# A change to a kernel

A Trainium2 kernel in Tile. Each change is traced through the code before it is run; then its result is given, and at the end why.

## The inputs

From the reference program:

~~~python
D_MODEL = 2048
BATCH = 1
SEQ = 256
DEPTH = 1
GRID_W = 64
MEM_LEN = 256
Q_BLOCK = 128
ROPE_THETA = 10000.0
A_HEADS = 8
A_KV_HEADS = 2
A_GROUP = A_HEADS // A_KV_HEADS
A_HEAD_DIM = 128
A_WIDTH = A_HEADS * A_HEAD_DIM
B_HEADS = 8
B_Q_RANK = 512
B_KV_RANK = 512
B_NOPE = 128
B_ROPE = 64
B_V = 128
B_WIDTH = B_HEADS * B_V
MIX_WIDTH = A_WIDTH + B_WIDTH
COLS_QA = A_HEADS * A_HEAD_DIM
COLS_KA = A_KV_HEADS * A_HEAD_DIM
COLS_VA = A_KV_HEADS * A_HEAD_DIM
COLS_CQ = B_Q_RANK
COLS_CKV = B_KV_RANK
COLS_KR = B_ROPE
IN_COLS = COLS_QA + COLS_KA + COLS_VA + COLS_CQ + COLS_CKV + COLS_KR
SPLITS = (COLS_QA,
          COLS_QA + COLS_KA,
          COLS_QA + COLS_KA + COLS_VA,
          COLS_QA + COLS_KA + COLS_VA + COLS_CQ,
          COLS_QA + COLS_KA + COLS_VA + COLS_CQ + COLS_CKV)
MEM_HEADS = 4
MEM_HEAD_DIM = 128
MEM_WIDTH = MEM_HEADS * MEM_HEAD_DIM
D_FF = 4 * D_MODEL
ALPHA = (2.0 * DEPTH) ** 0.25
BETA = (8.0 * DEPTH) ** -0.25
LN_EPS = 1e-5
def setup_inputs(seed: int = 0) -> dict:
    key = jax.random.key(seed)
    ks = jax.random.split(key, 24)
    f32 = jnp.float32
    def w(k, fan_in, fan_out, scale=1.0):
        return jax.random.normal(k, (DEPTH, fan_in, fan_out), f32) * (fan_in ** -0.5) * scale
    def gain(k, n):
        return 1.0 + 0.02 * jax.random.normal(k, (DEPTH, n), f32)
    def bias(k, n):
        return 0.02 * jax.random.normal(k, (DEPTH, n), f32)
    return {
        "x": jax.random.normal(ks[0], (BATCH, SEQ, D_MODEL), f32),
        "mem": jax.random.normal(ks[1], (BATCH, MEM_LEN, D_MODEL), f32),
        "w_in": w(ks[2], D_MODEL, IN_COLS),
        "g_qa": gain(ks[3], A_HEAD_DIM),
        "g_ka": gain(ks[4], A_HEAD_DIM),
        "g_cq": gain(ks[5], B_Q_RANK),
        "w_uq": w(ks[6], B_Q_RANK, B_HEADS * (B_NOPE + B_ROPE)),
        "g_ckv": gain(ks[7], B_KV_RANK),
        "w_ukv": w(ks[8], B_KV_RANK, B_HEADS * (B_NOPE + B_V)),
        "w_out": w(ks[9], MIX_WIDTH, D_MODEL, BETA),
        "ln1_g": gain(ks[10], D_MODEL),
        "ln1_b": bias(ks[11], D_MODEL),
        "mem_ln_g": gain(ks[12], D_MODEL),
        "mem_ln_b": bias(ks[13], D_MODEL),
        "w_q_mem": w(ks[14], D_MODEL, MEM_WIDTH),
        "w_kv_mem": w(ks[15], D_MODEL, 2 * MEM_WIDTH),
        "w_o_mem": w(ks[16], MEM_WIDTH, D_MODEL, BETA),
        "ln2_g": gain(ks[17], D_MODEL),
        "ln2_b": bias(ks[18], D_MODEL),
        "w_mlp_in": w(ks[19], D_MODEL, D_FF, BETA),
        "w_mlp_out": w(ks[20], D_FF, D_MODEL, BETA),
        "ln3_g": gain(ks[21], D_MODEL),
        "ln3_b": bias(ks[22], D_MODEL),
    }
def setup_inputs(seed=0):
    import zlib
    import numpy as np
    out = dict(_drawn_inputs(seed))
    spreads = {}
    factors = {'g_qa': 8.0,
     'g_ka': 8.0,
     'g_cq': 8.0,
     'g_ckv': 8.0,
     'ln1_g': 2.848,
     'ln1_b': 2.895,
     'mem_ln_g': 8.0,
     'mem_ln_b': 26.151,
     'ln2_g': 7.607,
     'ln2_b': 7.651,
     'ln3_g': 7.657,
     'ln3_b': 7.822}
    for name, (base, spread) in spreads.items():
        noise = np.random.default_rng([zlib.crc32(name.encode()), seed]).standard_normal(out[name].shape)
        drawn = base * np.exp(spread * noise) if base else spread * noise
        out[name] = __import__('jax').numpy.asarray(drawn.astype(out[name].dtype))
    for name, factor in factors.items():
        out[name] = (out[name] * factor).astype(out[name].dtype)
    return out
~~~

## The kernel

This version passes the check below.

~~~python
from collections import deque
from contextlib import ExitStack
import numpy as np
import concourse.bass as bass
import concourse.tile as tile
from concourse import mybir
from concourse.masks import make_identity
from concourse._compat import with_exitstack
F32 = mybir.dt.float32
F32R = mybir.dt.float32r
BF16 = mybir.dt.bfloat16
AF = mybir.ActivationFunctionType
ALU = mybir.AluOpType
AX = mybir.AxisListType
P = 128
S = 256
D = 2048
KT = D // P
NB = S // P
DFF = 4 * D
HA, KVA, DH = 8, 2, 128
HB, ROPE = 8, 64
HM = 4
RANK = 512
ALPHA = 2.0 ** 0.25
LN_EPS = 1e-5
RMS_EPS = 1e-6
SC_A = float(DH) ** -0.5
SC_B = float(DH + ROPE) ** -0.5
CH = 16
NCH = DFF // P // CH
@with_exitstack
def encoder_kernel(ctx: ExitStack, tc: tile.TileContext, t, out):
    nc = tc.nc
    const = ctx.enter_context(tc.tile_pool(name="const", bufs=1))
    big = ctx.enter_context(tc.tile_pool(name="big", bufs=3))
    rawp = ctx.enter_context(tc.tile_pool(name="rawp", bufs=3))
    wsp = ctx.enter_context(tc.tile_pool(name="wsp", bufs=4))
    midp = ctx.enter_context(tc.tile_pool(name="midp", bufs=1))
    resp = ctx.enter_context(tc.tile_pool(name="resp", bufs=2))
    tmp = ctx.enter_context(tc.tile_pool(name="tmp", bufs=7))
    ptp = ctx.enter_context(tc.tile_pool(name="ptp", bufs=2))
    small = ctx.enter_context(tc.tile_pool(name="small", bufs=6))
    psA = ctx.enter_context(tc.tile_pool(name="psA", bufs=4, space=bass.MemoryType.PSUM))
    psT = ctx.enter_context(tc.tile_pool(name="psT", bufs=4, space=bass.MemoryType.PSUM))
    ident = const.tile([P, P], F32, name="ident")
    make_identity(nc, ident)
    mhalf = const.tile([P, 8], F32, name="mhalf")
    nc.gpsimd.memset(mhalf, -0.5)
    def f(ap):
        return ap.bitcast(F32)
    def acc_tile():
        return psA.tile([P, 512], F32, tag="acc", name="acc")
    def att_tile():
        return psT.tile([P, 512], F32, tag="att", name="att")
    def tmp_tile():
        return tmp.tile([P, 512], F32, tag="tmp", name="tmp")
    def raw_tile():
        return rawp.tile([P, 2048], F32, tag="raw", name="raw")
    def pin(ins, pinned):
        return tc.keep_in_program_order(ins) if pinned else ins
    def split(hi, lo, src, scale=None, pinned=False):
        if scale is None:
            pin(nc.scalar.activation(hi, src, AF.Copy), pinned)
            return pin(nc.vector.tensor_tensor(out=lo, in0=src, in1=f(hi), op=ALU.subtract), pinned)
        else:
            nc.scalar.activation(hi, src, AF.Copy, scale=scale)
            nc.vector.scalar_tensor_tensor(
                out=lo, in0=src, scalar=scale, in1=f(hi), op0=ALU.mult, op1=ALU.subtract)
    def rsqrt(src, n, scale, eps):
        v = small.tile([P, 8], F32, tag="rs_v", name="rs_v")
        nc.vector.tensor_scalar(out=v[:, :n], in0=src, scalar1=scale, scalar2=eps,
                                op0=ALU.mult, op1=ALU.add)
        r = small.tile([P, 8], F32, tag="rs_r", name="rs_r")
        nc.gpsimd.tensor_tensor(out=r[:, :n], in0=v[:, :n], in1=mhalf[:, :n], op=ALU.pow)
        return r[:, :n]
    side = deque()
    def pump(n=1):
        for _ in range(n):
            if side:
                side.popleft()()
    ones = const.tile([P, P], BF16, name="ones")
    nc.vector.memset(ones, 1.0)
    def busy(n):
        ps = acc_tile()
        for _ in range(n):
            tc.keep_in_program_order(
                nc.tensor.matmul(ps, ones, ones[:, None, :].broadcast_to([P, 4, P]),
                                 start=True, stop=True))
    busy(8)
    class Stream:
        def __init__(self, ap, fine=0, beside=1):
            self.ap, self.n, self.fine, self.beside, self.pinned = ap, 0, fine, beside, False
        def next(self, hi=None, lo=None):
            u, h = divmod(self.n, 2)
            size = self.ap.shape[2]
            w = size // 2
            if h == 0:
                self.raw = raw_tile()
            g = w // 2 if u < self.fine else w
            if u < self.fine:
                for i, o in enumerate(range(h * w, h * w + w, g)):
                    self.before(4 * u + 2 * h + i)
                    nc.sync.dma_start(self.raw[:, o:o + g], self.ap[u][:, o:o + g])
            elif h == 0:
                nc.sync.dma_start(self.raw[:, :size], self.ap[u])
            self.n += 1
            if hi is None:
                hi = wsp.tile([P, 1024], F32R, tag="w_hi", name="w_hi")
                lo = wsp.tile([P, 1024], F32R, tag="w_lo", name="w_lo")
            for o in range(0, w, g):
                split(hi[:, o:o + g], lo[:, o:o + g], self.raw[:, h * w + o:h * w + o + g],
                      pinned=self.pinned)
            pump(self.beside)
            return hi[:, :w], lo[:, :w]
    def mm3(ps, ah, al, bh, bl, start, stop):
        nc.tensor.matmul(ps, ah, bh, start=start, stop=False)
        nc.tensor.matmul(ps, ah, bl, start=False, stop=False)
        nc.tensor.matmul(ps, al, bh, start=False, stop=stop)
    def proj_tokens(stream, xt, nk, cols, before=None, by_block=None, wide=None, tiles=None):
        ps = [(tiles or acc_tile)() for _ in range(NB + bool(by_block))]
        parts, k = [], 0
        while k < nk:
            if before is not None:
                before(k)
            hi, lo = stream.next() if wide is None else wide(k)
            kk = hi.shape[1] // cols
            hi = hi.rearrange("p (k c) -> p k c", c=cols)
            lo = lo.rearrange("p (k c) -> p k c", c=cols)
            parts.append([(k + j, hi[:, j, :], lo[:, j, :]) for j in range(kk)])
            k += kk
            if not by_block:
                tokens_mm(ps, xt, parts.pop(), nk, 0, cols, range(NB))
        if by_block:
            half = cols // 2
            pieces = [(0, 0, cols, ps[0]), (1, 0, half, ps[1]), (1, half, half, ps[2])]
            for b, c, w, p_ in pieces:
                for part in parts:
                    tokens_mm({b: p_}, xt, part, nk, c, w, [b])
        else:
            pieces = [(b, 0, cols, ps[b]) for b in range(NB)]
        return pieces if by_block is not None else ps
    def tokens_mm(ps, xt, part, nk, c, w, blocks):
        for k, hi, lo in part:
            for b in blocks:
                o = b * P
                mm3(ps[b][:, :w], xt[:, k, o:o + P], xt[:, k, S + o:S + o + P],
                    hi[:, c:c + w], lo[:, c:c + w], k == 0, k == nk - 1)
    def cols_mm(ps, hi, lo, xt, k, nk):
        nc.tensor.matmul(ps, hi, xt[:, k, 0:S], start=k == 0, stop=False)
        nc.tensor.matmul(ps, hi, xt[:, k, S:2 * S], start=False, stop=False)
        nc.tensor.matmul(ps, lo, xt[:, k, 0:S], start=False, stop=k == nk - 1)
    def cols_wide(outs, hi, lo, xt, k, nk):
        def his():
            for i, ps in enumerate(outs):
                nc.tensor.matmul(ps, hi[:, i * P:(i + 1) * P], xt[:, k, :],
                                 start=k == 0, stop=k == nk - 1)
        def los():
            for i, ps in enumerate(outs):
                nc.tensor.matmul(ps[:, 0:S], lo[:, i * P:(i + 1) * P], xt[:, k, 0:S],
                                 start=False, stop=False)
        for part in ((los, his) if k == nk - 1 else (his, los)):
            part()
    def transpose_split(dst, src, k0, b, nk=4, width=P):
        ps = att_tile()
        for j in range(nk):
            nc.tensor.transpose(ps[:, j * P:(j + 1) * P], src[:, j * P:(j + 1) * P], ident)
        o = b * P
        v = ps[:, :nk * P].rearrange("p (k c) -> p k c", c=P)
        split(dst[:, k0:k0 + nk, o:o + P], dst[:, k0:k0 + nk, S + o:S + o + P], v)
    tab_a = resp.tile([P, D], F32, tag="res", name="tab_a")
    tab_b = resp.tile([P, D], F32, tag="res", name="tab_b")
    gcq, gckv = tab_a[:, 0:512], tab_a[:, 512:1024]
    tab = tab_a[:, 1024:2048].rearrange("p (i b c) -> p i b c", i=4, b=NB)
    cs_n, gr = tab_b[:, 0:512], tab_b[:, 512:1024]
    krt = tab_b[:, 1536:1792].rearrange("p (i b c) -> p i b c", i=2, b=NB)
    qrt = const.tile([P, 2, S], F32, name="qrt")
    gbt = const.tile([P, 3, 2, KT], F32, name="gbt")
    xt_t = big.tile([P, KT * 512], F32R, tag="big", name="xt")
    xt = xt_t.rearrange("p (k c) -> p k c", c=512)
    x_raw = big.tile([P, 8192], F32, tag="big", name="x_raw")
    def load_x(k):
        n = 1 if k < 2 else 0 if k % 2 else 2
        if not n:
            return
        src = x_raw[:, k * S:(k + n) * S]
        nc.sync.dma_start(src, t["xT"][k // 4][:, (k % 4) * S:(k % 4 + n) * S])
        split(xt[:, k:k + n, 0:S], xt[:, k:k + n, S:2 * S], src.rearrange("p (k c) -> p k c", c=S))
    def load_tables():
        nc.sync.dma_start(cs_n, t["rope_a"])
        nc.sync.dma_start(gr, t["g_qk"].partition_broadcast(P))
        nc.sync.dma_start(krt, t["rope_kr"])
        for i in range(4):
            cs = cs_n[:, (i % 2) * 256:(i % 2) * 256 + 256].rearrange("p (b d) -> p b d", b=NB)
            g = gr[:, i * DH:(i + 1) * DH]
            for b in range(NB):
                nc.gpsimd.tensor_tensor(out=tab[:, i, b, :], in0=cs[:, b, :], in1=g, op=ALU.mult)
    def load_more():
        nc.sync.dma_start(gckv, t["g_ckv"].partition_broadcast(P))
        nc.sync.dma_start(gcq, t["g_cq"].partition_broadcast(P))
        nc.sync.dma_start(qrt, t["rope_qr"])
        nc.sync.dma_start(gbt, t["norm_rows"])
    attA = big.tile([P, 8192], F32R, tag="big", name="attA")
    qa = attA[:, 0:4096].rearrange("p (h c) -> p h c", c=512)
    ka = attA[:, 4096:5120].rearrange("p (h c) -> p h c", c=512)
    va = attA[:, 5120:6144].rearrange("p (s c) -> p s c", c=512)
    cq = attA[:, 6144:8192].rearrange("p (k c) -> p k c", c=512)
    ckv = midp.tile([P, 2048], F32R, tag="mid", name="ckv").rearrange("p (k c) -> p k c", c=512)
    kr = const.tile([P, 1024], F32R, name="kr").rearrange("p (e c) -> p e c", c=512)
    def latent(stream, g, dst):
        ps = proj_tokens(stream, xt, KT, RANK)
        for b in range(NB):
            sq = tmp_tile()
            ss = small.tile([P, 1], F32, tag="ss", name="ss")
            nc.scalar.activation(sq, ps[b], AF.Square, accum_out=ss)
            r = rsqrt(ss, 1, 1.0 / RANK, RMS_EPS)
            cn = tmp_tile()
            nc.vector.scalar_tensor_tensor(out=cn, in0=ps[b], scalar=r, in1=g,
                                           op0=ALU.mult, op1=ALU.mult)
            transpose_split(dst, cn, 0, b)
    def qk_heads(ps, b, nh, tc_, ts_, dst, h0, sc=1.0):
        w = nh * DH
        v = ps[:, :w].rearrange("p (h c) -> p h c", c=DH)
        sq = tmp_tile()
        nc.scalar.activation(sq[:, :w], ps[:, :w], AF.Square)
        ss = small.tile([P, 4], F32, tag="ssq", name="ssq")
        nc.vector.reduce_sum(ss[:, :nh], sq[:, :w].rearrange("p (h c) -> p h c", c=DH), axis=AX.X)
        r = rsqrt(ss[:, :nh], nh, 1.0 / (DH * sc * sc), RMS_EPS / (sc * sc))
        H = DH // 2
        a = tmp_tile()
        av = a[:, :w].rearrange("p (h c) -> p h c", c=DH)
        c = tmp_tile()
        cv = c[:, :w].rearrange("p (h c) -> p h c", c=DH)
        def bc(x):
            return x[:, None, :].broadcast_to([P, nh, x.shape[1]])
        nc.vector.tensor_tensor(out=av, in0=v, in1=bc(tc_), op=ALU.mult)
        for i in range(2):
            j = 1 - i
            nc.vector.tensor_tensor(out=cv[:, :, i * H:(i + 1) * H], in0=v[:, :, j * H:(j + 1) * H],
                                    in1=bc(ts_[:, i * H:(i + 1) * H]), op=ALU.mult)
        nc.gpsimd.tensor_tensor(out=a[:, :w], in0=a[:, :w], in1=c[:, :w], op=ALU.add)
        nc.vector.tensor_tensor(out=av, in0=av, in1=r[:, :, None].broadcast_to([P, nh, DH]),
                                op=ALU.mult)
        transpose_split(dst, a, h0, b, nk=nh)
    class Heads:
        def __init__(self):
            self.live = []
        def step(self, head=None):
            if head is not None:
                self.live.append(head)
            self.live = [g for g in reversed(self.live) if next(g, "end") != "end"][::-1]
        def finish(self):
            while self.live:
                self.step()
    def attention(terms, v_of, ot, kt):
        yield from values((yield from softmax(terms)), v_of, ot, kt)
    def softmax(terms, pt=None):
        s = att_tile()
        sv = s.rearrange("p (b c) -> p b c", c=S)
        for b in range(NB):
            o = b * P
            for i, (q, k) in enumerate(terms):
                mm3(sv[:, b, :], q[:, o:o + P], q[:, S + o:S + o + P], k[:, 0:S], k[:, S:2 * S],
                    i == 0, i == len(terms) - 1)
        nm = small.tile([P, NB], F32, tag="nm", name="nm")
        nc.vector.tensor_reduce(out=nm, in_=sv, axis=AX.X, op=ALU.max, negate=True)
        e = tmp_tile()
        ev = e.rearrange("p (b c) -> p b c", c=S)
        z = small.tile([P, NB], F32, tag="z", name="z")
        for b in range(NB):
            nc.scalar.activation(ev[:, b, :], sv[:, b, :], AF.Exp, bias=nm[:, b:b + 1],
                                 accum_out=z[:, b:b + 1])
        rz = small.tile([P, NB], F32, tag="rz", name="rz")
        nc.vector.reciprocal(rz, z)
        for b in range(NB):
            nc.vector.tensor_scalar(out=ev[:, b, :], in0=ev[:, b, :], scalar1=rz[:, b:b + 1],
                                    scalar2=None, op0=ALU.mult)
        yield
        pp = att_tile()
        for b in range(NB):
            for st in range(NB):
                nc.tensor.transpose(pp[:, st * S + b * P:st * S + b * P + P],
                                    ev[:, b, st * P:(st + 1) * P], ident)
        if pt is None:
            pt = ptp.tile([P, 1024], F32R, tag="pt", name="pt")
        split(pt[:, 0:512], pt[:, 512:1024], pp)
        yield
        return pt
    def values(pt, v_of, ot, kt):
        op = att_tile()
        for st in range(NB):
            vh, vl = v_of(st)
            nc.tensor.matmul(op[:, :S], vh, pt[:, st * S:(st + 1) * S], start=st == 0, stop=False)
            nc.tensor.matmul(op[:, :S], vh, pt[:, 512 + st * S:512 + (st + 1) * S],
                             start=False, stop=False)
            nc.tensor.matmul(op[:, :S], vl, pt[:, st * S:(st + 1) * S], start=False,
                             stop=st == NB - 1)
        split(ot[:, kt, 0:S], ot[:, kt, S:2 * S], op[:, :S])
        yield
    ot_t = big.tile([P, 8192], F32R, tag="big", name="ot")
    ot = ot_t.rearrange("p (k c) -> p k c", c=512)
    attB = big.tile([P, 8192], F32R, tag="big", name="attB")
    vb = attB[:, 0:4096].rearrange("p (s l c) -> p s l c", s=NB, l=2)
    rot = attB[:, 4096:8192].rearrange("p (n c) -> p n c", c=512)
    s_b = Stream(t["w_b"])
    qr_w = {}
    def mla_cols(hi, lo, xt_):
        ps = acc_tile()[:, :S]
        for k in range(4):
            c = slice(k * P, (k + 1) * P)
            cols_mm(ps, hi[:, c], lo[:, c], xt_, k, 4)
        return ps
    def mla_proj(p):
        if p % 2 == 0:
            qr_w["w"] = s_b.next()
        hi, lo = qr_w["w"]
        o = (p % 2) * 512
        ps = mla_cols(hi[:, o:o + 512], lo[:, o:o + 512], cq)
        tt = tmp_tile()
        sw, a = tt[:, 0:S], tt[:, S:2 * S]
        nc.scalar.activation(sw[0:64], ps[64:128], AF.Copy)
        nc.scalar.activation(sw[64:128], ps[0:64], AF.Copy)
        nc.vector.tensor_tensor(out=a, in0=ps, in1=qrt[:, 0, :], op=ALU.mult)
        nc.gpsimd.tensor_tensor(out=sw, in0=sw, in1=qrt[:, 1, :], op=ALU.mult)
        nc.vector.tensor_tensor(out=a, in0=a, in1=sw, op=ALU.add)
        dst = rot[:, 6 + p % 2, :]
        split(dst[:, 0:S], dst[:, S:2 * S], a)
        for i, (xt_, sc) in enumerate(((cq, SC_B), (ckv, None))):
            hi, lo = s_b.next()
            for j in range(2):
                ps = mla_cols(hi[:, j * 512:(j + 1) * 512], lo[:, j * 512:(j + 1) * 512], xt_)
                dst = rot[:, i * 3 + (2 * p + j) % 3, :]
                split(dst[:, 0:S], dst[:, S:2 * S], ps, sc)
    def mla_head(h):
        return attention([(rot[:, h % 3, :], rot[:, 3 + h % 3, :]),
                   (rot[:, 6 + (h // 2) % 2, :], kr[:, h % 2, :])],
                  lambda st: (vb[:, st, 0, h * P:(h + 1) * P], vb[:, st, 1, h * P:(h + 1) * P]),
                  ot, 8 + h)
    def gqa_head(h):
        g = h // (HA // KVA)
        return attention([(qa[:, h, :], ka[:, g, :])],
                  lambda st: (va[:, st, g * P:(g + 1) * P], va[:, st, 256 + g * P:256 + (g + 1) * P]),
                  ot, h)
    def q_group(g4, before=None, fine=0):
        stream = Stream(t["w_qa"][g4 * 4:g4 * 4 + 4], fine)
        stream.before = load_x
        ps = proj_tokens(stream, xt, KT, 512, before)
        for b in range(NB):
            qk_heads(ps[b], b, 4, tab[:, 0, b, :], tab[:, 1, b, :], qa, g4 * 4, SC_A)
    def prologue(k):
        if k == 14:
            load_tables()
    q_group(0, prologue, 4)
    ps = proj_tokens(Stream(t["w_ka"]), xt, KT, KVA * DH)
    for b in range(NB):
        qk_heads(ps[b], b, KVA, tab[:, 2, b, :], tab[:, 3, b, :], ka, 0)
    load_more()
    ps = proj_tokens(Stream(t["w_vkr"]), xt, KT, KVA * DH + ROPE)
    for b in range(NB):
        split(va[:, b, 0:256], va[:, b, 256:512], ps[b][:, 0:256])
        krn = tmp_tile()
        v = ps[b][:, 256:256 + ROPE]
        a, c, e = krn[:, 0:64], krn[:, 64:128], krn[:, 256:512]
        nc.vector.tensor_tensor(out=a, in0=v, in1=krt[:, 0, b, :], op=ALU.mult)
        for i in range(2):
            j = 1 - i
            nc.vector.tensor_tensor(out=c[:, i * 32:(i + 1) * 32], in0=v[:, j * 32:(j + 1) * 32],
                                    in1=krt[:, 1, b, i * 32:(i + 1) * 32], op=ALU.mult)
        nc.gpsimd.memset(e, 0.0)
        for par in range(2):
            dst = e[:, par * P:(par + 1) * P].rearrange("p (i g c) -> p i g c", g=2, c=32)
            nc.vector.tensor_tensor(
                out=dst[:, :, par, :], in0=a.rearrange("p (i c) -> p i c", c=32),
                in1=c.rearrange("p (i c) -> p i c", c=32), op=ALU.add)
        transpose_split(kr, e, 0, b, nk=2)
    heads = Heads()
    for h in range(4):
        heads.step(gqa_head(h))
    heads.finish()
    q_group(1)
    for h in range(4, HA):
        heads.step(gqa_head(h))
    heads.finish()
    latent(Stream(t["w_ckv"]), gckv, ckv)
    latent(Stream(t["w_cq"]), gcq, cq)
    res = [resp.tile([P, D], F32, tag="res", name=f"res{b}") for b in range(NB)]
    for b in range(NB):
        nc.sync.dma_start(res[b], t["x"][b * P:(b + 1) * P, :])
    s_out = Stream(t["w_out"])
    def out_part1(n):
        ps = proj_tokens(s_out, ot, 8, 512)
        for b in range(NB):
            r = res[b][:, n * 512:(n + 1) * 512]
            nc.vector.scalar_tensor_tensor(out=r, in0=r, scalar=ALPHA, in1=ps[b],
                                           op0=ALU.mult, op1=ALU.add)
    s_vb = Stream(t["w_vb"])
    for n in range(2):
        ps = proj_tokens(s_vb, ckv, RANK // P, 512)
        for b in range(NB):
            split(vb[:, b, 0, n * 512:(n + 1) * 512], vb[:, b, 1, n * 512:(n + 1) * 512], ps[b])
    mla_proj(0)
    for p in range(4):
        heads.step(mla_head(2 * p))
        heads.step(mla_head(2 * p + 1))
        if p == 3:
            heads.finish()
        if p < 3:
            mla_proj(p + 1)
        out_part1(p)
    def stats_tile():
        return [small.tile([P, 5, 6], F32, tag="bn", name="bn"), 0]
    def stats(st, x):
        nc.vector.bn_stats(st[0][:, st[1], :], x)
        st[1] += 1
    def moments(st):
        mv = small.tile([P, 2], F32, tag="mv", name="mv")
        nc.vector.bn_aggr(mv, st[0][:, :st[1], :])
        return mv[:, 0:1], rsqrt(mv[:, 1:2], 1, 1.0, LN_EPS)
    def res_chunk(b, n):
        return res[b][:, n * 512:(n + 1) * 512]
    def norm_transposed(x, sts, i, dst, vec=False, before=None):
        mom = [moments(sts[b]) for b in range(NB)]
        ahead = []
        def scale(n):
            if before is not None:
                before(n)
            for b in range(NB):
                mu, r = mom[b]
                ins = nc.vector.tensor_scalar(out=x(b, n), in0=x(b, n), scalar1=mu, scalar2=r,
                                              op0=ALU.subtract, op1=ALU.mult)
                if n and ahead:
                    tc.add_manual_dep(ins.ins, ahead[0], mybir.DependencyInfo(
                        mybir.DependencyClass.NoSync, mybir.DependencyReason.DATA))
            if vec and not n:
                ahead.append(ins.ins.name)
        def turn(k, n=2):
            ps, y = att_tile(), tmp_tile()
            for j in range(n):
                for b in range(NB):
                    o = j * S + b * P
                    nc.tensor.transpose(ps[:, o:o + P],
                                        x(b, k // 4)[:, (k % 4 + j) * P:(k % 4 + j + 1) * P], ident)
                o = slice(j * S, (j + 1) * S)
                g, c = gbt[:, i, 0, k + j:k + j + 1], gbt[:, i, 1, k + j:k + j + 1]
                if j == 1 and vec:
                    nc.vector.tensor_scalar(out=y[:, o], in0=ps[:, o], scalar1=g, scalar2=c,
                                            op0=ALU.mult, op1=ALU.add)
                else:
                    nc.scalar.activation(y[:, o], ps[:, o], AF.Identity, scale=g, bias=c)
            ins = split(dst[:, k:k + n, 0:S], dst[:, k:k + n, S:2 * S],
                        y[:, :n * S].rearrange("p (j c) -> p j c", j=n))
        pieces = [lambda: scale(0)]
        for n in range(4):
            pieces.append(lambda n=n: turn(4 * n))
            if n < 3:
                pieces.append(lambda n=n: scale(n + 1))
            pieces.append(lambda n=n: turn(4 * n + 2))
        return pieces
    def residual(name):
        rows = {}
        def load(n):
            for w in "gb":
                rows[w] = tmp_tile()
                nc.sync.dma_start(rows[w], t[f"{name}_{w}"][n * 512:(n + 1) * 512].partition_broadcast(P))
        def step(n, w, b):
            r = res[b][:, n * 512:(n + 1) * 512]
            nc.vector.tensor_tensor(out=r, in0=r, in1=rows[w], op=ALU.mult if w == "g" else ALU.add)
        def first(n):
            load(n)
            step(n, "g", 0)
        pieces = []
        for n in range(4):
            pieces.append(lambda n=n: first(n))
            pieces += [lambda n=n, w=w, b=b: step(n, w, b) for w, b in (("g", 1), ("b", 0), ("b", 1))]
        return pieces
    def big3(name):
        return big.tile([P, 8192], F32R, tag="big", name=name).rearrange("p (k c) -> p k c", c=512)
    sts = [stats_tile() for _ in range(NB)]
    ot2 = ot[:, 8:16, :]
    def out_part2(n):
        ps = proj_tokens(s_out, ot2, 8, 512, by_block=n == 3)
        for b, c, w, p_ in ps:
            r = res[b][:, n * 512 + c:n * 512 + c + w]
            nc.vector.tensor_tensor(out=r, in0=r, in1=p_[:, :w], op=ALU.add)
            stats(sts[b], r)
    def mem_chunk(b, n):
        m = tmp_tile()
        nc.sync.dma_start(m, t["mem"][b * P:(b + 1) * P, n * 512:(n + 1) * 512])
        return m
    memt = big3("memt")
    msts = [stats_tile() for _ in range(NB)]
    for n in range(4):
        for b in range(NB):
            stats(msts[b], mem_chunk(b, n))
    mem = [[None] * 4 for _ in range(NB)]
    def mem_load(n):
        for b in range(NB):
            mem[b][n] = mem_chunk(b, n)
    side.extend(norm_transposed(lambda b, n: mem[b][n], msts, 0, memt, before=mem_load))
    for n in range(4):
        out_part2(n)
    km = midp.tile([P, 2048], F32R, tag="mid", name="km").rearrange("p (h c) -> p h c", c=512)
    s_km = Stream(t["w_km"])
    def mem_k(h):
        ps = acc_tile()[:, :S]
        for half in range(2):
            hi, lo = s_km.next()
            for j in range(8):
                c = slice(j * P, (j + 1) * P)
                cols_mm(ps, hi[:, c], lo[:, c], memt, half * 8 + j, KT)
        split(km[:, h, 0:S], km[:, h, S:2 * S], ps)
    x1t = big3("x1t")
    side.extend(norm_transposed(res_chunk, sts, 1, x1t))
    attC = big.tile([P, 8192], F32R, tag="big", name="attC")
    vm = attC[:, 0:2048].rearrange("p (s l c) -> p s l c", s=NB, l=2)
    qm = attC[:, 2048:4096].rearrange("p (h c) -> p h c", c=512)
    om = attC[:, 4096:6144].rearrange("p (h c) -> p h c", c=512)
    def together(nexts, xt_, mm, outs):
        n = len(outs)
        for k in range(0, KT, 8 // n):
            hi, lo = nexts(k)
            for j in range(8 // n):
                for i in range(n):
                    c = slice((j * n + i) * P, (j * n + i + 1) * P)
                    mm(outs[i], hi[:, c], lo[:, c], xt_, k + j, KT)
    s_qm = Stream(t["w_qm"], beside=2)
    wide0 = []
    def mem_q(g):
        outs = [acc_tile()[:, :S] for _ in range(2)]
        together(lambda k: s_qm.next(), x1t, cols_mm, outs)
        for j in range(2):
            h = 2 * g + j
            split(qm[:, h, 0:S], qm[:, h, S:2 * S], outs[j], SC_A)
    def mem_scores(h):
        pt = attC[:, 6144 + (h - 2) * 1024:6144 + (h - 1) * 1024] if h >= 2 else None
        return softmax([(qm[:, h, :], km[:, h, :])], pt)
    def mem_values(h, pt):
        return values(pt, lambda st: (vm[:, st, 0, h * P:(h + 1) * P], vm[:, st, 1, h * P:(h + 1) * P]),
               om, h)
    s_km.beside = 2
    for h in range(HM):
        mem_k(h)
    pump(len(side))
    side.extend(residual("ln1"))
    mem_q(0)
    mem_q(1)
    s_mi0 = Stream(t["w_mi"][0:4], beside=0)
    wide_0 = big.tile([P, 8192], F32R, tag="big", name="wide_0").rearrange("p (u l c) -> p u l c", l=2, c=1024)
    side.extend([lambda u=u: s_mi0.next(wide_0[:, u, 0, :], wide_0[:, u, 1, :]) for u in range(4)])
    probs = [None] * HM
    def mem_weights(h):
        probs[h] = yield from mem_scores(h)
    for h in range(HM):
        heads.step(mem_weights(h))
    heads.finish()
    ps = proj_tokens(Stream(t["w_vm"]), memt, KT, 512)
    for b in range(NB):
        split(vm[:, b, 0, :], vm[:, b, 1, :], ps[b])
    for h in range(HM):
        for _ in mem_values(h, probs[h]):
            pass
    pump(len(side))
    sts = [stats_tile() for _ in range(NB)]
    s_om = Stream(t["w_om"])
    for n in range(4):
        ps = proj_tokens(s_om, om, HM, 512, by_block=n == 3)
        for b, c, w, p_ in ps:
            r = res[b][:, n * 512 + c:n * 512 + c + w]
            nc.vector.scalar_tensor_tensor(out=r, in0=r, scalar=ALPHA, in1=p_[:, :w],
                                           op0=ALU.mult, op1=ALU.add)
            stats(sts[b], r)
    x2t = big3("x2t")
    s_mi0.pinned = True
    w_mi0 = [(wide_0[:, u, 0, :], wide_0[:, u, 1, :]) for u in range(4)]
    for i, piece in enumerate(norm_transposed(res_chunk, sts, 2, x2t, vec=True)):
        piece()
        if i in (5, 7, 9, 11):
            w_mi0.append(s_mi0.next())
    s_in, s_mo = Stream(t["w_mi"][4:]), Stream(t["w_mo"])
    sts = [stats_tile() for _ in range(NB)]
    def hidden(ps, ht, j):
        tt = tmp_tile()
        lo, h = tt[:, 0:S], tt[:, S:2 * S]
        nc.scalar.activation(lo, ps[:, S:2 * S], AF.Copy)
        nc.vector.tensor_tensor(out=h, in0=ps[:, 0:S], in1=lo, op=ALU.add)
        nc.vector.scalar_tensor_tensor(out=lo, in0=h, scalar=0.0, in1=h, op0=ALU.max, op1=ALU.mult)
        split(ht[:, j, 0:S], ht[:, j, S:2 * S], lo)
    def last_weights(k):
        hi, lo = wide_w[0][:, k * 512:(k + 2) * 512], wide_w[1][:, k * 512:(k + 2) * 512]
        u, h = divmod(k, 4)
        if h == 0:
            wide_w[2] = raw_tile()
            nc.sync.dma_start(wide_w[2], t["w_mo"][s_mo.ap.shape[0] - 4 + u])
        split(hi, lo, wide_w[2][:, h * 512:(h + 2) * 512])
        return hi, lo
    G = 4
    def hidden_group(nexts, tiles, ht, j0):
        outs = [tiles() for _ in range(G)]
        for k in range(0, KT, 2):
            hi, lo = nexts(k)
            for i in range(2):
                cols_wide(outs, hi[:, i * G * P:(i + 1) * G * P], lo[:, i * G * P:(i + 1) * G * P],
                          x2t, k + i, KT)
        for i in range(G):
            hidden(outs[i], ht, j0 + i)
    for c in range(NCH):
        ht = big3(f"ht{c}")
        for g in range(CH // G):
            first = c == 0 and g == 0
            hidden_group((lambda k: w_mi0[k // 2]) if first else (lambda k: s_in.next()),
                         att_tile if g % 2 else acc_tile, ht, g * G)
            if first:
                side.extend(residual("ln2"))
        for n in range(4):
            tiles = att_tile if n >= 2 else acc_tile
            if c == NCH - 1 and n == 3:
                wide_w = [big.tile([P, 8192], F32R, tag="big", name=f"w{i}") for i in range(2)] + [None]
                ps = proj_tokens(None, ht, CH, 512, by_block=True, wide=last_weights, tiles=tiles)
            else:
                ps = proj_tokens(s_mo, ht, CH, 512, by_block=False, tiles=tiles)
            for b, o, w, p_ in ps:
                r = res[b][:, n * 512 + o:n * 512 + o + w]
                if c == 0:
                    nc.vector.scalar_tensor_tensor(out=r, in0=r, scalar=ALPHA, in1=p_[:, :w],
                                                   op0=ALU.mult, op1=ALU.add)
                else:
                    nc.vector.tensor_tensor(out=r, in0=r, in1=p_[:, :w], op=ALU.add)
                if c == NCH - 1:
                    stats(sts[b], r)
    g3, b3 = raw_tile(), raw_tile()
    nc.sync.dma_start(g3, t["ln3_g"].partition_broadcast(P))
    nc.sync.dma_start(b3, t["ln3_b"].partition_broadcast(P))
    for b in range(NB):
        mu, r = moments(sts[b])
        cols = [slice(o, o + w) for o, w in
                ((0, 512), (512, 512), (1024, 512), (1536, 256), (1792, 256))]
        def shift(c):
            pin(nc.vector.scalar_tensor_tensor(
                out=res[b][:, c], in0=res[b][:, c], scalar=mu, in1=g3[:, c],
                op0=ALU.subtract, op1=ALU.mult), True)
        shift(cols[0])
        for i, c in enumerate(cols):
            if i + 1 < len(cols):
                shift(cols[i + 1])
            pin(nc.vector.scalar_tensor_tensor(
                out=res[b][:, c], in0=res[b][:, c], scalar=r, in1=b3[:, c],
                op0=ALU.mult, op1=ALU.add), True)
            nc.sync.dma_start(out[b * P:(b + 1) * P, c], res[b][:, c])
def _rows(w, kt, cols):
    k, n = w.shape
    u = w.reshape(k // (kt * P), kt, P, n // cols, cols)
    return np.ascontiguousarray(u.transpose(3, 0, 2, 1, 4)).reshape(-1, P, kt * cols)
def _pairs(w, d):
    s = w.shape[:-1]
    return np.swapaxes(w.reshape(*s, -1, d // 2, 2), -1, -2).reshape(*s, -1)
def _angles(rot):
    f32 = np.float32
    row = np.repeat(np.arange(S // 64, dtype=f32), 64)
    col = np.tile(np.arange(64, dtype=f32), S // 64)
    q = rot // 4
    inv = f32(10000.0) ** (-np.arange(q, dtype=f32) / f32(q))
    return np.concatenate([row[:, None] * inv, col[:, None] * inv], axis=-1).astype(f32)
def _layout(i):
    f32 = np.float32
    a = {}
    x = np.asarray(i["x"])[0]
    a["x"] = x
    a["xT"] = np.ascontiguousarray(x.T.reshape(4, 4, P, S).transpose(0, 2, 1, 3)).reshape(4, P, 4 * S)
    a["mem"] = np.asarray(i["mem"])[0]
    w = np.asarray(i["w_in"])[0]
    qa, ka, va, cq, ckv, kr = np.split(w, np.cumsum([1024, 256, 256, 512, 512]), axis=1)
    a["w_qa"] = _rows(_pairs(qa, DH), 4, 512)
    a["w_ka"] = _rows(_pairs(ka, DH), 8, 256)
    a["w_vkr"] = _rows(np.concatenate([va, _pairs(kr, ROPE)], axis=1), 4, 320)
    a["w_cq"] = _rows(cq, 4, 512)
    a["w_ckv"] = _rows(ckv, 4, 512)
    gains = []
    for n in ("g_qa", "g_ka"):
        g = _pairs(np.asarray(i[n])[0], DH)
        gains += [g, g[DH // 2:], g[:DH // 2]]
    a["g_qk"] = np.concatenate(gains)
    a["g_cq"], a["g_ckv"] = np.asarray(i["g_cq"])[0], np.asarray(i["g_ckv"])[0]
    uq = np.asarray(i["w_uq"])[0].reshape(RANK, HB, DH + ROPE)
    ukv = np.asarray(i["w_ukv"])[0].reshape(RANK, HB, 2 * DH)
    def cols(m):
        return m.reshape(4, P, P).transpose(1, 0, 2).reshape(P, 512)
    halves = []
    for p in range(4):
        if p % 2 == 0:
            for pp in (p, p + 1):
                r = _pairs(uq[:, 2 * pp:2 * pp + 2, DH:], ROPE).reshape(RANK, 2, 2, 32)
                halves.append(cols(np.ascontiguousarray(r.transpose(0, 2, 1, 3)).reshape(RANK, P)))
        halves += [cols(uq[:, 2 * p + j, :DH]) for j in range(2)]
        halves += [cols(ukv[:, 2 * p + j, :DH]) for j in range(2)]
    a["w_b"] = np.ascontiguousarray(
        np.stack(halves).reshape(5, 4, P, 512).transpose(0, 2, 1, 3)).reshape(5, P, 2048)
    a["w_vb"] = _rows(np.ascontiguousarray(ukv[:, :, DH:]).reshape(RANK, HB * DH), 4, 512)
    wo = np.asarray(i["w_out"])[0]
    a["w_out"] = np.concatenate([_rows(wo[:1024], 4, 512), _rows(wo[1024:], 4, 512)])
    kv = np.asarray(i["w_kv_mem"])[0]
    a["w_km"] = _rows(kv[:, :512], 16, P)
    a["w_vm"] = _rows(kv[:, 512:], 4, 512)
    a["w_qm"] = _rows(np.asarray(i["w_q_mem"])[0], 8, 256)
    a["w_om"] = _rows(np.asarray(i["w_o_mem"])[0], 4, 512)
    mi = np.asarray(i["w_mlp_in"])[0]
    a["w_mi"] = _rows(mi, 4, 512)
    mo = np.asarray(i["w_mlp_out"])[0]
    a["w_mo"] = np.concatenate([_rows(mo[c * CH * P:(c + 1) * CH * P], 4, 512) for c in range(NCH)])
    for n in ("ln1", "ln2", "ln3", "mem_ln"):
        for s in "gb":
            a[f"{n}_{s}"] = np.asarray(i[f"{n}_{s}"])[0]
    a["norm_rows"] = np.ascontiguousarray(np.stack(
        [[a[f"{n}_{s}"].reshape(KT, P) for s in "gb"] for n in ("mem_ln", "ln1", "ln2")]
    ).transpose(3, 0, 1, 2))
    ang = _angles(DH)
    c, s = np.cos(ang).astype(f32), np.sin(ang).astype(f32)
    cc, ss = np.concatenate([c, c], 1), np.concatenate([-s, s], 1)
    def nat(m):
        return np.ascontiguousarray(m.reshape(NB, P, -1).transpose(1, 0, 2)).reshape(P, -1)
    a["rope_a"] = np.concatenate([nat(cc), nat(ss)], axis=1)
    ang = _angles(ROPE)
    c, s = np.cos(ang).astype(f32), np.sin(ang).astype(f32)
    cc, ss = np.concatenate([c, c], 1), np.concatenate([-s, s], 1)
    a["rope_kr"] = np.concatenate([nat(cc), nat(ss)], axis=1).reshape(P, 2, NB, ROPE)
    ct, st = c.T, s.T
    a["rope_qr"] = np.ascontiguousarray(
        np.stack([np.concatenate([ct] * 4), np.concatenate([-st, -st, st, st])], axis=1))
    a["rope_qr"] = (a["rope_qr"] * f32(SC_B)).astype(f32)
    return a
def kernel(**inputs):
    import concourse.bacc as bacc
    from concourse.bass_utils import run_bass_kernel_spmd
    nc = bacc.Bacc("TRN2", target_bir_lowering=False, num_devices=1)
    arrays, aps = {}, {}
    for name, v in _layout(inputs).items():
        v = np.ascontiguousarray(v)
        arrays[f"in_{name}"] = v
        aps[name] = nc.dram_tensor(f"in_{name}", v.shape, mybir.dt.from_np(v.dtype),
                                   kind="ExternalInput").ap()
    out = nc.dram_tensor("out_y", (S, D), F32, kind="ExternalOutput").ap()
    with tile.TileContext(nc, schedule_with_timeline_sim=True) as tc:
        encoder_kernel(tc, aps, out)
    r = run_bass_kernel_spmd(nc, [arrays], core_ids=[0])
    return r.results[0]["out_y"].reshape(1, S, D)
~~~

## The check

Each version is built for the chip and then run in the instruction-level simulator with its race detector on. The run must end, and the outputs must be finite and agree with the reference within bounds. A version can fail by a data race, a semaphore race, a deadlock, NaN or inf, wrong values, a read of memory that it has not written, or a refusal by the build. The simulator fills memory that was never written with NaN and refuses most reads of bytes that still belong to an earlier tile. Tile gives a tile its slot at its first write; tiles of one tag take their slots in the order in which the code first writes them, while other ready work may be reordered; a deadlock over slots is found when the kernel is built.

## Change 1, to the kernel above

~~~diff
--- before.py
+++ after.py
@@ -36,11 +36,12 @@
     big = ctx.enter_context(tc.tile_pool(name="big", bufs=3))
     rawp = ctx.enter_context(tc.tile_pool(name="rawp", bufs=3))
     wsp = ctx.enter_context(tc.tile_pool(name="wsp", bufs=4))
-    midp = ctx.enter_context(tc.tile_pool(name="midp", bufs=1))
     resp = ctx.enter_context(tc.tile_pool(name="resp", bufs=2))
     tmp = ctx.enter_context(tc.tile_pool(name="tmp", bufs=7))
-    ptp = ctx.enter_context(tc.tile_pool(name="ptp", bufs=2))
     small = ctx.enter_context(tc.tile_pool(name="small", bufs=6))
+    early = ExitStack()
+    midp = early.enter_context(tc.tile_pool(name="midp", bufs=1))
+    ptp = early.enter_context(tc.tile_pool(name="ptp", bufs=2))
     psA = ctx.enter_context(tc.tile_pool(name="psA", bufs=4, space=bass.MemoryType.PSUM))
     psT = ctx.enter_context(tc.tile_pool(name="psT", bufs=4, space=bass.MemoryType.PSUM))
     ident = const.tile([P, P], F32, name="ident")
@@ -576,56 +577,163 @@
         piece()
         if i in (5, 7, 9, 11):
             w_mi0.append(s_mi0.next())
-    s_in, s_mo = Stream(t["w_mi"][4:]), Stream(t["w_mo"])
+    early.close()
+    late = ctx.enter_context(tc.tile_pool(name="late", bufs=1))
+    s_in = Stream(t["w_mi"][4:])
     sts = [stats_tile() for _ in range(NB)]
-    def hidden(ps, ht, j):
+    ht = big3("ht")
+    sums_h = late.tile([P, 4096], F32R, name="sums_h").rearrange("p (u l c) -> p u l c", l=2, c=512)
+    wx = big.tile([P, 8192], F32, tag="big", name="wx")
+    raw2, sums_w = [[wx[:, o:o + 2048] for o in (i, i + 2048)] for i in (0, 4096)]
+    def square(ps):
         tt = tmp_tile()
         lo, h = tt[:, 0:S], tt[:, S:2 * S]
         nc.scalar.activation(lo, ps[:, S:2 * S], AF.Copy)
         nc.vector.tensor_tensor(out=h, in0=ps[:, 0:S], in1=lo, op=ALU.add)
         nc.vector.scalar_tensor_tensor(out=lo, in0=h, scalar=0.0, in1=h, op0=ALU.max, op1=ALU.mult)
-        split(ht[:, j, 0:S], ht[:, j, S:2 * S], lo)
+        return lo
+    def hidden(ps, j):
+        r = []
+        for i in range(2):
+            r.append(square(ps[i]))
+            split(ht[:, j + i, 0:S], ht[:, j + i, S:2 * S], r[i])
+        if strassen(j // 2):
+            (a11, a21), (a12, a22) = [(x[:, 0:P], x[:, P:S]) for x in r]
+            s = tmp_tile()
+            s1, s2, s3, s4 = [s[:, o:o + P] for o in range(0, 4 * P, P)]
+            for o, a, b, op in ((s1, a21, a22, ALU.subtract), (s3, a11, a21, ALU.subtract),
+                                (s2, s1, a11, ALU.subtract), (s4, a12, s2, ALU.add)):
+                nc.vector.tensor_tensor(out=o, in0=a, in1=b, op=op)
+            split(sums_h[:, j // 4, 0, :], sums_h[:, j // 4, 1, :], s)
+    def strassen(p):
+        return p % 2 == 1
     def last_weights(k):
         hi, lo = wide_w[0][:, k * 512:(k + 2) * 512], wide_w[1][:, k * 512:(k + 2) * 512]
         u, h = divmod(k, 4)
         if h == 0:
             wide_w[2] = raw_tile()
-            nc.sync.dma_start(wide_w[2], t["w_mo"][s_mo.ap.shape[0] - 4 + u])
+            nc.sync.dma_start(wide_w[2], t["w_ml"][4 + u])
         split(hi, lo, wide_w[2][:, h * 512:(h + 2) * 512])
         return hi, lo
     G = 4
-    def hidden_group(nexts, tiles, ht, j0):
+    def hidden_group(nexts, tiles, j0):
         outs = [tiles() for _ in range(G)]
         for k in range(0, KT, 2):
             hi, lo = nexts(k)
             for i in range(2):
                 cols_wide(outs, hi[:, i * G * P:(i + 1) * G * P], lo[:, i * G * P:(i + 1) * G * P],
                           x2t, k + i, KT)
-        for i in range(G):
-            hidden(outs[i], ht, j0 + i)
+        for i in range(0, G, 2):
+            hidden(outs[i:i + 2], j0 + i)
+    units = [(c, q, p) for c in range(NCH) for q in range(2) for p in range(CH // 2)
+             if not (c == NCH - 1 and q == 1)]
+    loaded = deque()
+    def load_unit(chunk):
+        if not units or units[0][0] != chunk:
+            return
+        c, q, p = units.pop(0)
+        seven = strassen(p)
+        raw = raw_tile() if seven else raw2[p // 2 % 2]
+        nc.sync.dma_start(raw, t["w_mo"][(c * 2 + q) * (CH // 2) + p])
+        s = None
+        if seven:
+            s = sums_w[p // 2 % 2]
+            b12, b22, b21 = [raw[:, o:o + 512] for o in (0, 1024, 1536)]
+            def add(out, a, b):
+                nc.gpsimd.tensor_tensor(out=out, in0=a, in1=b, op=ALU.add)
+            add(s[:, 0:512], raw[:, 512:1024], b12)
+            add(s[:, 1024:1536], s[:, 0:512], b22)
+            add(s[:, 512:1024], b22, b12)
+            add(s[:, 1536:2048], s[:, 1024:1536], b21)
+        loaded.append((raw, s))
+    def part(src):
+        w = src.shape[1]
+        hi = wsp.tile([P, 1024], F32R, tag="w_hi", name="w_hi")
+        lo = wsp.tile([P, 1024], F32R, tag="w_lo", name="w_lo")
+        split(hi[:, :w], lo[:, :w], src)
+        pump()
+        return [(hi[:, o:o + 512], lo[:, o:o + 512]) for o in range(0, w, 512)]
+    def pair_product(c, q):
+        x11, x12, x21, x22 = [acc_tile() for _ in range(4)]
+        p1, p5, p6, p7 = [att_tile() for _ in range(4)]
+        n = CH // 2
+        for p in range(n):
+            load_unit(c)
+            raw, s = loaded.popleft()
+            k = 2 * p
+            def a(k_, b):
+                return ht[:, k_, b * P:(b + 1) * P], ht[:, k_, S + b * P:S + (b + 1) * P]
+            def sm(i):
+                return (sums_h[:, p // 2, 0, i * P:(i + 1) * P], sums_h[:, p // 2, 1, i * P:(i + 1) * P])
+            if strassen(p):
+                first, last = p == 1, p == n - 1
+                for src, todo in ((raw[:, 512:1536], ((p1, a(k, 0), first), (x12, sm(3), False))),
+                                  (raw[:, 1536:2048], ((x11, a(k + 1, 0), False),)),
+                                  (s[:, 0:1024], ((p5, sm(0), first), (p7, sm(2), first))),
+                                  (s[:, 1024:2048], ((p6, sm(1), first), (x21, a(k + 1, 1), False)))):
+                    for (hi, lo), (ps, (ah, al), start) in zip(part(src), todo):
+                        mm3(ps, ah, al, hi, lo, start, last)
+            else:
+                for i in range(2):
+                    w = part(raw[:, i * 1024:(i + 1) * 1024])
+                    for (hi, lo), to in zip(w, ((x12, x22), (x11, x21))):
+                        for b in range(2):
+                            ah, al = a(k + i, b)
+                            mm3(to[b], ah, al, hi, lo, p == 0 and i == 0, to[b] is x22 and p == n - 2 and i == 1)
+        cols = [slice((2 * q + i) * 512, (2 * q + i + 1) * 512) for i in range(2)]
+        r11, r12, r21, r22 = [res[b][:, cc] for b in range(NB) for cc in cols]
+        def first_add(r, ps):
+            if c == 0:
+                nc.vector.scalar_tensor_tensor(out=r, in0=r, scalar=ALPHA, in1=ps,
+                                               op0=ALU.mult, op1=ALU.add)
+            else:
+                nc.vector.tensor_tensor(out=r, in0=r, in1=ps, op=ALU.add)
+        def add(o, x, y, op=ALU.add, eng=nc.vector):
+            eng.tensor_tensor(out=o, in0=x, in1=y, op=op)
+        rest = nc.gpsimd if q == 1 else nc.vector
+        first_add(r22, x22)
+        m1 = tmp_tile()
+        nc.scalar.activation(m1, p1, AF.Copy)
+        first_add(r12, x12)
+        first_add(r11, x11)
+        add(r12, r12, p5)
+        add(r22, r22, p5)
+        u3 = tmp_tile()
+        u2 = tmp_tile()
+        add(u2, m1, p6)
+        add(u3, u2, p7)
+        first_add(r21, x21)
+        add(r11, r11, m1, eng=rest)
+        add(r12, r12, u2, ALU.subtract, rest)
+        add(r21, r21, u3, eng=rest)
+        add(r22, r22, u3, ALU.subtract, rest)
+        if c == NCH - 1:
+            for b, r in ((0, r11), (0, r12), (1, r21), (1, r22)):
+                stats(sts[b], r)
     for c in range(NCH):
-        ht = big3(f"ht{c}")
         for g in range(CH // G):
             first = c == 0 and g == 0
+            if g == CH // G - 1:
+                load_unit(c)
+                load_unit(c)
             hidden_group((lambda k: w_mi0[k // 2]) if first else (lambda k: s_in.next()),
-                         att_tile if g % 2 else acc_tile, ht, g * G)
+                         att_tile if g % 2 else acc_tile, g * G)
             if first:
                 side.extend(residual("ln2"))
-        for n in range(4):
-            tiles = att_tile if n >= 2 else acc_tile
-            if c == NCH - 1 and n == 3:
-                wide_w = [big.tile([P, 8192], F32R, tag="big", name=f"w{i}") for i in range(2)] + [None]
-                ps = proj_tokens(None, ht, CH, 512, by_block=True, wide=last_weights, tiles=tiles)
-            else:
-                ps = proj_tokens(s_mo, ht, CH, 512, by_block=False, tiles=tiles)
-            for b, o, w, p_ in ps:
-                r = res[b][:, n * 512 + o:n * 512 + o + w]
-                if c == 0:
-                    nc.vector.scalar_tensor_tensor(out=r, in0=r, scalar=ALPHA, in1=p_[:, :w],
-                                                   op0=ALU.mult, op1=ALU.add)
+        for q in range(2):
+            if c < NCH - 1 or q == 0:
+                pair_product(c, q)
+                continue
+            s_ml = Stream(t["w_ml"])
+            for n in (2, 3):
+                if n == 3:
+                    wide_w = [big.tile([P, 8192], F32R, tag="big", name=f"w{i}") for i in range(2)] + [None]
+                    ps = proj_tokens(None, ht, CH, 512, by_block=True, wide=last_weights, tiles=att_tile)
                 else:
+                    ps = proj_tokens(s_ml, ht, CH, 512, by_block=False, tiles=acc_tile)
+                for b, o, w, p_ in ps:
+                    r = res[b][:, n * 512 + o:n * 512 + o + w]
                     nc.vector.tensor_tensor(out=r, in0=r, in1=p_[:, :w], op=ALU.add)
-                if c == NCH - 1:
                     stats(sts[b], r)
     g3, b3 = raw_tile(), raw_tile()
     nc.sync.dma_start(g3, t["ln3_g"].partition_broadcast(P))
@@ -705,7 +813,11 @@
     mi = np.asarray(i["w_mlp_in"])[0]
     a["w_mi"] = _rows(mi, 4, 512)
     mo = np.asarray(i["w_mlp_out"])[0]
-    a["w_mo"] = np.concatenate([_rows(mo[c * CH * P:(c + 1) * CH * P], 4, 512) for c in range(NCH)])
+    m = mo.reshape(NCH, CH // 2, 2, P, 2, 2, 512)
+    order = [m[:, :, i, :, :, j, :] for i, j in ((0, 1), (0, 0), (1, 1), (1, 0))]
+    m = np.stack(order, axis=4).transpose(0, 3, 1, 2, 4, 5).reshape(NCH * CH, P, 2048)
+    a["w_mo"] = m[:-CH // 2]
+    a["w_ml"] = _rows(mo[-CH * P:, 1024:], 4, 512)
     for n in ("ln1", "ln2", "ln3", "mem_ln"):
         for s in "gb":
             a[f"{n}_{s}"] = np.asarray(i[f"{n}_{s}"])[0]
~~~

### Trace

1. The diff, in order.
 - Pools: `midp` and `ptp` move after `small`, onto a separate `early` stack.
 - After the ln2 transposes: `early.close()`, then pool `late` with `sums_h` [P,4096] F32R. One `ht` and one `wx` take tag "big"; `wx` is cut into `raw2` and `sums_w`.
 - `hidden` works on pairs of 128-row blocks and, for odd pairs, writes `sums_h`.
 - `last_weights` reads `t["w_ml"][4 + u]`.
 - `units`, `load_unit`, `part` and `pair_product` are new and use tags raw, w_hi, w_lo, tmp and all eight PSUM slots.
 - The chunk loop calls `pair_product`, except chunk 3, q 1, which keeps the plain product from `w_ml`.
 - Host layout: `w_mo` is reordered and `w_ml` added.

2. SBUF space.
 - big 3×32768 = 98304, rawp 24576, wsp 8×4096 = 32768, resp 16384, tmp 14336, midp 8192, ptp 8192.
 - const is 512+32+256+2048+384+4096 = 7328; small is about 2304.
 - The sum is about 212384 of about 212,800 bytes. The passing kernel has the same set.
 - `late` is 4096×4 = 16384, exactly midp plus ptp. These were the last SBUF pools opened, so the hole is contiguous at the top. psA and psT, opened later, are PSUM.

3. Is anything of `midp` or `ptp` still read after `early.close()`? `ckv` ends with `mla_proj`; `km` ends with `mem_scores`; the `pt` tiles end with `mem_values`. All of these precede the `s_om` loop in the code. The first write of `sums_h` comes in the first `hidden_group`, and Tile generates the semaphores for reused bytes. No later line names those tiles.

4. "big" slots, three.
 - Before the change area, `attC`, `wide_0` and `x2t` hold them.
 - `ht` is first written in `hidden` of c=0, g=0, and takes `attC`'s slot, last read by the `om` products.
 - `wx` is first written by `load_unit` at c=0, g=3. It needs `wide_0`, last read as `w_mi0` in g=0.
 - At the end `w0` and `w1` need two slots: `x2t` ends with the last `hidden_group`, and `wx` ends with `pair_product(3, 0)`. `ht` remains. Every wait points backwards in program order, so no cycle forms here.

5. `units` walk.
 - c=0, g=3 loads p=0 into `raw2[0]` and p=1 into a raw tile.
 - `pair_product(0,0)` step p loads p+2; steps 6 and 7 load p=0,1 of q=1.
 - q=1 steps 6 and 7 meet `units[0][0] != chunk` and return, so the queue is empty at the next chunk. In chunk 3 the list runs out at q=0 steps 6 and 7 and `not units` returns.
 - The largest index is (3·2+0)·8+7 = 55. `m[:-CH // 2]` is `m[:-8]` of 64 rows, giving 56. In range.

6. Could a prefetch overwrite a unit still waiting? Even p uses `raw2[p // 2 % 2]`: p=0→0, 2→1, 4→0, 6→1. At step 2, p=4 is written into `raw2[0]`, whose reader p=0 was emitted two steps earlier. `sums_w` for p=5 is written at step 3 over p=1's, read at step 1. Across q, step 6 writes `raw2[0]` (last user p=4) while p=6 uses `raw2[1]`. The tracked WAR dependence orders each one.

7. Raw slots: the p=1 tile is held through group g=3, while `s_in` needs four tiles in turn from the other two slots. During the product at most two unit tiles are held (p=1 and p=3 at step 1). Three slots suffice.

8. Host layout: axes of `m` are c, p, i, P, q, j, 512. After the stack at axis 4 they are c, p, P, q, unit, 512; the transpose gives c, q, p, P, unit, 512. The order is b12, b11, b22, b21, which matches `raw[:, o:o + 512] for o in (0, 1024, 1536)` and `raw[:, 512:1024]`.

9. The additions in `load_unit` have plus signs where the usual seven-product scheme has minus. Is the algebra wrong?
 - s1=a21−a22, s3=a11−a21, s2=s1−a11, s4=a12+s2. T=b11+b12+b22.
 - p1=a11·b11, p5=s1(b11+b12), p7=s3(b22+b12), p6=s2·T. x12 gains s4·b22, x11 gains a12·b21, x21 gains a22(T+b21).
 - Out11: x11+p1 = a11b11+a12b21.
 - Out12: p5−p6 = a11·T−(a21−a22)b22; minus p1 and plus s4·b22 gives a11b12+a12b22.
 - u3 = p1+p6+p7 = a21b11−a22·T, so Out21 = a21b11+a22b21.
 - Out22: p5−u3 = a21b12+a22b22. All four hold.

10. Sum indices: `hidden` has j=2,6,10,14 for odd pairs, and `j // 4` = 0..3; the reader uses `p // 2` for p=1,3,5,7, also 0..3. `s` holds s1..s4 in order, matching `sm(0)` to `sm(3)`. The loop makes s1, s3, s2, s4, so s2 reads a written s1. `a11, a21` are the two token halves of `r[0]`, as `a(k, b)` indexes them.

11. PSUM flags: eight [P,512] fp32 tiles are eight whole banks, so no two groups share one. The Trainium skill's PSUM page says a `first_mm` clears the bits of the whole bank.
 - At p=0, i=0, `part` gives b12 to x12, x22 and b11 to x11, x21: each gets start once, on mm3's first matmul.
 - p1, p5, p6, p7 start at p=1.
 - A middle trip, p=3, has no start. At p=6, i=1, x22 stops; at p=7 the other seven stop, each through `last`.
 - No start recurs.

12. Evacuation operands: `first_add` has one PSUM input; `add(r12, r12, p5)`, `add(u2, m1, p6)`, `add(u3, u2, p7)` each have one. `m1` is copied by ScalarE. For q=1 `rest` is GpSimd, and its operands are res slices, m1, u2, u3, all SBUF. The skill's PSUM page forbids GpSimd a PSUM operand; none occurs.

13. tmp, seven slots: evacuation holds three (m1, u2, u3), `hidden` three (two squares and `s`), and residual rows two at a time. The 16 ln2 pieces are pumped in groups g=1 and 2 of chunk 0 (8 calls each), before `load_unit` and before `first_add` reads res. Transient overlap only delays, since GpSimd's last adds need no further tmp slot.

14. wsp: each `part` pair is consumed by the matmuls that follow it, with widths 1024, 512, 1024, 1024 and zips of 2, 1, 2, 2 products. `hi[:, :w]` covers every slice read.

15. Tail: `w_ml` is 8 units; n=2 consumes 0..3 through `s_ml`, n=3 reads 4..7. `stats` counts: block 0 gets 2+1+1 = 4, block 1 gets 2+1+2 = 5, within [P,5,6]. Chunk 3's q=1 adds without ALPHA, which c=0 applied to those columns.

16. Precision: sums are formed in fp32 and then split into hi and lo, with three products as elsewhere. Only half the pairs use the scheme, and each result differs by a few added terms, so rounding grows by a small factor.

17. Forecast: no fault was found. The riskiest new access is `sums_h` over the bytes of the closed pools, closed by `early.close()` standing after every reader, with an equal 16384 bytes; next is the `wx` ring, closed by the two-step lookahead. A pass is expected; the remaining doubts are the tight pool space and the numerical bound.

Verdict before the run: it passes the check (chance of passing: 88 in 100).

### Result

The version passed the check. It also gave the right result on a Trainium2 chip.

## Why change 1 passed

A near version deadlocked:

~~~text
DeadlockException: Deadlock detected!
Tile raw2_7809 (needed by I-7810, InstDMACopy from kernel.py::637) is waiting for a slot of tag 'raw2' (without tag= or offset=, a tile's tag is its name) of pool 'raw2' (bufs=2); all of that tag's slots are held by raw2_7030, raw2_7107.
Tile raw_7821 (needed by I-7822, InstDMACopy from kernel.py::107) is waiting for a slot of tag 'raw' (without tag= or offset=, a tile's tag is its name) of pool 'rawp' (bufs=3); all of that tag's slots are held by raw_7064, raw_7141, raw_7811.
If the tiles on a line above must be live at the same time, raise bufs= for their tag or give some of them another tag.
[cut]
~~~

From that version to this one (the hunks that bear on the fault; one other is left out):

~~~diff
--- before.py
+++ after.py
@@ -579,11 +579,11 @@
             w_mi0.append(s_mi0.next())
     early.close()
-    raw2 = ctx.enter_context(tc.tile_pool(name="raw2", bufs=2))
+    late = ctx.enter_context(tc.tile_pool(name="late", bufs=1))
     s_in = Stream(t["w_mi"][4:])
     sts = [stats_tile() for _ in range(NB)]
     ht = big3("ht")
-    hx = big.tile([P, 8192], F32R, tag="big", name="hx")
-    sums_h = hx[:, 0:4096].rearrange("p (u l c) -> p u l c", l=2, c=512)
-    sums_w = [f(hx[:, o:o + 2048]) for o in (4096, 6144)]
+    sums_h = late.tile([P, 4096], F32R, name="sums_h").rearrange("p (u l c) -> p u l c", l=2, c=512)
+    wx = big.tile([P, 8192], F32, tag="big", name="wx")
+    raw2, sums_w = [[wx[:, o:o + 2048] for o in (i, i + 2048)] for i in (0, 4096)]
     def square(ps):
         tt = tmp_tile()
@@ -629,10 +629,10 @@
              if not (c == NCH - 1 and q == 1)]
     loaded = deque()
-    def load_unit():
-        if not units:
+    def load_unit(chunk):
+        if not units or units[0][0] != chunk:
             return
         c, q, p = units.pop(0)
         seven = strassen(p)
-        raw = raw_tile() if seven else raw2.tile([P, 2048], F32, tag="raw2", name="raw2")
+        raw = raw_tile() if seven else raw2[p // 2 % 2]
         nc.sync.dma_start(raw, t["w_mo"][(c * 2 + q) * (CH // 2) + p])
         s = None
@@ -659,5 +659,5 @@
         n = CH // 2
         for p in range(n):
-            load_unit()
+            load_unit(c)
             raw, s = loaded.popleft()
             k = 2 * p
@@ -715,6 +715,6 @@
             first = c == 0 and g == 0
             if g == CH // G - 1:
-                load_unit()
-                load_unit()
+                load_unit(c)
+                load_unit(c)
             hidden_group((lambda k: w_mi0[k // 2]) if first else (lambda k: s_in.next()),
                          att_tile if g % 2 else acc_tile, g * G)
~~~

The easiest place to break is the prefetch across chunks. `load_unit` runs two units ahead. The test `units[0][0] != chunk` makes it return in the last two steps of a chunk, so `loaded` is empty when the next chunk starts. Group g=3 then adds p=0 and p=1, of which only p=1 holds a raw slot, and the eight `s_in.next()` calls turn four raw tiles through the other two.

The near version lacked the test. The end of chunk 0 loaded two units of chunk 1, and g=3 loaded two more, so the lead grew from two to four, then to six in chunk 2. The ids fit that point, likely chunk 2: raw2_7030 and raw2_7107 are p=0 and p=2, raw_7064 and raw_7141 are p=1 and p=3, raw2_7809 is p=4, raw_7811 is p=5.

All three raw slots then hold units, and the stream's raw_7821 waits. Their readers come after that stream's splits: tiles of w_hi and w_lo are first written in code order, so those slots cannot come free. The rule is the stated slot order plus the slot counts in the code and message. `wx` slices also remove the raw2 tag; keeping the pool with the new test was not run.

The trace in hindsight. The forecast was right. Step 5 decided it: `units[0][0] != chunk` empties the queue at a chunk's end. Step 7 counted the raw slots that follow from it: one held through g=3, four stream tiles through the other two.

Step 17 ranked `sums_h` and `wx` as riskiest, whereas the near version broke on the lead in `load_unit`, which steps 5 and 7 had already closed. Step 16 estimated rounding without a figure. The pass settles both doubts of step 17 for this input: the pools fit and the numerical bound is met. The correct chip run separately supports the result there.

To carry over. When a prefetch queue is filled both before a loop and inside it, count the units left in it at each outer trip's end; a leftover adds to the lead every trip, until units fill a tag that a stream emitted before their readers also needs.
